# A change to a kernel

A Trainium2 kernel in Tile for eight cores. Each change is traced through the code before it is run; then its result is given, and at the end why.

## The inputs

From the reference program:

~~~python
D_MODEL = 2048
BATCH = 1
SEQ = 256
DEPTH = 1
D_MIX = D_MODEL
ATTN_WIDTH = D_MIX // 2
HGRN_WIDTH = D_MIX - ATTN_WIDTH
ATTN_HEAD_DIM = 128
N_ATTN_HEADS = ATTN_WIDTH // ATTN_HEAD_DIM
HGRN_HEAD_DIM = 128
N_HGRN_HEADS = HGRN_WIDTH // HGRN_HEAD_DIM
IN_COLS = 3 * ATTN_WIDTH + 4 * HGRN_WIDTH
MOBA_BLOCK = 256
MOBA_TOPK = 3
MOBA_Q_BLOCK = 64
HGRN_CHUNK = 64
N_GROUPS = 4
EXPERTS_PER_GROUP = 4
N_EXPERTS = N_GROUPS * EXPERTS_PER_GROUP
TOPK_IN_GROUP = 2
D_EXPERT = D_MODEL // 2
RMS_EPS = 1e-6
kernel_name = "hymba_moba_hgrn2_hmoe_block"
_drawn_inputs = setup_float32
def setup_float32(seed: int = 0) -> dict:
    key = jax.random.key(0)
    ks = jax.random.split(key, 16)
    f32 = jnp.float32
    def nrm(k, shape, scale):
        return jax.random.normal(k, shape, f32) * scale
    return {
        "x": nrm(ks[0], (BATCH, SEQ, D_MODEL), 1.0),
        "norm_mix_g": 1.0 + nrm(ks[1], (DEPTH, D_MODEL), 0.02),
        "w_in": nrm(ks[2], (DEPTH, D_MODEL, IN_COLS), D_MODEL ** -0.5),
        "hgrn_lb_logits": nrm(ks[3], (DEPTH + 1, HGRN_WIDTH), 0.5),
        "hgrn_out_norm_g": 1.0 + nrm(ks[4], (DEPTH, HGRN_HEAD_DIM), 0.02),
        "w_out": nrm(ks[5], (DEPTH, D_MIX, D_MODEL), D_MIX ** -0.5),
        "norm_ffn_g": 1.0 + nrm(ks[6], (DEPTH, D_MODEL), 0.02),
        "w_group_router": nrm(ks[7], (DEPTH, D_MODEL, N_GROUPS), D_MODEL ** -0.5),
        "b_group_router": nrm(ks[8], (DEPTH, N_GROUPS), 0.01),
        "w_expert_router": nrm(ks[9], (DEPTH, N_GROUPS, D_MODEL, EXPERTS_PER_GROUP), D_MODEL ** -0.5),
        "b_expert_router": nrm(ks[10], (DEPTH, N_GROUPS, EXPERTS_PER_GROUP), 0.01),
        "w_gate": nrm(ks[11], (DEPTH, N_EXPERTS, D_MODEL, D_EXPERT), D_MODEL ** -0.5),
        "w_up": nrm(ks[12], (DEPTH, N_EXPERTS, D_MODEL, D_EXPERT), D_MODEL ** -0.5),
        "w_down": nrm(ks[13], (DEPTH, N_EXPERTS, D_EXPERT, D_MODEL), D_EXPERT ** -0.5),
        "final_norm_g": 1.0 + nrm(ks[14], (D_MODEL,), 0.02),
    }
def setup_float32(seed=0):
    import zlib
    import numpy as np
    out = dict(_drawn_inputs(seed))
    spreads = {}
    factors = {'hgrn_out_norm_g': 3.393,
     'b_group_router': 6.41,
     'b_expert_router': 21.365,
     'final_norm_g': 7.759,
     'norm_ffn_g': 4.038}
    for name, (base, spread) in spreads.items():
        noise = np.random.default_rng([zlib.crc32(name.encode()), seed]).standard_normal(out[name].shape)
        drawn = base * np.exp(spread * noise) if base else spread * noise
        out[name] = __import__('jax').numpy.asarray(drawn.astype(out[name].dtype))
    for name, factor in factors.items():
        out[name] = (out[name] * factor).astype(out[name].dtype)
    return out
def setup_inputs():
    return {k: jnp.asarray(v).astype(jnp.bfloat16) for k, v in setup_float32(0).items()}
~~~

## The kernel

This version passes the check below. Parts that the changes do not touch are left out, as marked.

~~~python
import numpy as np
from concourse import mybir, bass
BF = mybir.dt.bfloat16
F16 = mybir.dt.float16
F32 = mybir.dt.float32
U8 = mybir.dt.uint8
U16 = mybir.dt.uint16
I32 = mybir.dt.int32
ALU = mybir.AluOpType
ACTF = mybir.ActivationFunctionType
AX = mybir.AxisListType
N_CORES = 8
T = 256
D = 2048
H = 128
EPS = 1e-6
KT = D // 128
FE = 1024
FT = FE // 128
CAP = 64
INFLIGHT = 4
LASTC = 3
NEG = -1e30
GROUPS = [list(range(N_CORES))]
def input_shard_spec():
    A = ("core_a", "core_b", "hbm")
    return {
        "w_gate": (None, A, None, None),
        "w_up": (None, A, None, None),
        "w_down": (None, A, None, None),
        "hgrn_lb_logits": (None, A),
        "w_group_router": (None, A, None),
        "w_expert_router": (None, None, A, None),
    }
def kernel(tc, ins, outs):
    nc = tc.nc
    vec, act, pool, pe, sp = nc.vector, nc.scalar, nc.gpsimd, nc.tensor, nc.sync
    pid_sp = sp.partition_id()
    pid_v = vec.partition_id()
# ... lines 40 to 48 left out
    NX = T - CAP
    ET = mybir.EngineType
# ... lines 51 to 55 left out
    ):
        def bank(shape, dt=F32):
            return psp.tile(shape, dt, tag="bank", name="bank")
        cco = keep.tile([128, 2], F32, name="cco")
        on = keep.tile([128, 128], BF, name="on")
        idb = keep.tile([128, 128], BF, name="idb")
        id16 = keep.tile([128, 128], F16, name="id16")
        id32 = keep.tile([128, 128], F32, name="id32")
        on32 = keep.tile([128, 128], F32, name="on32")
        us = keep.tile([128, 128], BF, name="us")
        iota = keep.tile([128, T], F16, name="iota")
        rev = keep.tile([128, 4], F32, name="rev")
        epsb = keep.tile([128, 1], F32, name="epsb")
        rv = keep.tile([1, 2048 + 128 + 20], BF, name="rv")
        gb = keep.tile([128, D], BF, name="gb")
        def rsqrt(dst, src):
            act.activation(dst, src, ACTF.Ln, bias=epsb[:, 0:1])
            act.activation(dst, dst, ACTF.Exp, scale=-0.5)
        wmoe = {}
        chain = []
        todo = []
        def sync_after(i, j, why):
            tc.add_manual_dep(
                i.ins, j.ins.name,
                mybir.DependencyInfo(mybir.DependencyClass.Sync, mybir.DependencyReason.DATA),
                reason=why,
            )
        def issue(n, after=None):
            for _ in range(min(n, len(todo))):
                mk, src, *last = todo.pop(0)
                i = sp.dma_start(out=mk(), in_=src)
                if not last:
                    chain.append(i)
                if len(chain) > INFLIGHT:
                    sync_after(i, chain[-1 - INFLIGHT], "bound the loads in flight")
                if after is not None:
                    sync_after(i, after, "leave the DMA engines to this send")
                    after = None
        def load_gu(nm, e, pl):
            src = ins[nm][0, e].rearrange("(k p) f -> p k f", p=128)
            for fp in range(4):
                for kh in range(2):
                    def mk(key=(nm, e, fp, kh), tag=f"{nm}{e}{fp}{kh}"):
                        wmoe[key] = pl.tile([128, 8, 256], BF, name=tag, tag=tag)
                        return wmoe[key][:]
                    todo.append((mk, src[:, 8 * kh:8 * kh + 8, 256 * fp:256 * fp + 256]))
        wz = keep.tile([128, 512], BF, name="wz")
        def warm(n, w=512):
            pw = bank([128, 512])
            for _ in range(n):
                pe.matmul(pw[:, 0:w], lhsT=on[:], rhs=wz[:, 0:w], start=True, stop=True)
        oall = keep.tile([128, 2, 8, T], F16, name="oall")
        wout_d = ins["w_out"][0].rearrange("(a r p) c -> p a r c", a=2, r=8)
        x1mine = keep.tile([128, 2, 256], BF, name="x1mine")
        lgmine = keep.tile([128, 2, 21], F32, name="lgmine")
        lgall = keep.tile([128, 8, 2, 21], F32, name="lgall")
        bias20 = keep.tile([128, 20], F32, name="bias20")
        g2T = keep.tile([128, KT], F32, name="g2T")
        g2c = keep.tile([128, 2], F32, name="g2c")
        with tc.sbuf_pool(name="ph1", bufs=1) as ph:
            wc = ph.tile([128, KT, 384], BF, name="wc", tag="wc")
            hT = ph.tile([128, KT, T], F16, name="hT", tag="hT")
            NL = 8
            kqt = ph.tile([128, 2, NL, T], F16, name="kqt")
            junk = ph.tile([128, 2, D], BF, name="junk", tag="jx")
            sdist = ph.tile([128, 2, T], F32, name="sdist")
            psnd = ph.tile([128, 8, T], F16, name="psnd", tag="psnd")
            prcv = ph.tile([128, 8 * T], F16, name="prcv")
            xt = ph.tile([128, 2, D], BF, name="xt")
            wa = ph.tile([128, KT, 256], BF, name="wa", tag="wa")
            wb = ph.tile([128, KT, 256], BF, name="wb", tag="wb")
            rows = ph.tile([16, 128], BF, name="rows")
# ... lines 128 to 130 left out
            rows2 = ph.tile([18, 128], BF, name="rows2")
# ... lines 132 to 167 left out
            a16 = [ph.tile([128, 128], F16, name=f"a16{i}") for i in range(3)]
            ti = ph.tile([128, 2, 128], I32, name="ti")
# ... lines 170 to 172 left out
            gl = ph.tile([128, 36], F32, name="gl")
            def norm_rows(src, c0, nr):
                pr = bank([128, 18], BF)
                pe.transpose(pr[:, 0:nr], src[0:nr, :], idb[0:nr, 0:nr])
                vec.tensor_copy(gl[:, c0:c0 + nr], pr[:, 0:nr])
# ... lines 178 to 187 left out
            ssq = ph.tile([128, 2], F32, name="ssq")
            rstd = ph.tile([128, 2], F32, name="rstd")
# ... lines 190 to 192 left out
            dg = ph.tile([128, 2, 128], F32, name="dg")
            for n in range(2):
                vec.tensor_scalar(dg[:, n, :], id32[:], rstd[:, n:n + 1], None, ALU.mult)
            rstdB = ph.tile([128, T], F32, name="rstdB")
            norm_rows(rows2, 16, 18)
            lbt = ph.tile([128, 4], F32, name="lbt")
# ... lines 199 to 206 left out
            lvl = ph.tile([128, 8, 128], U8, name="lvl")
# ... lines 208 to 210 left out
            def proj(j, k0, k1):
                for k in range(k0, k1):
                    pe.matmul(pps[j][:], lhsT=wsl[j][:, k, :], rhs=hT[:, k, :], start=(k == 0), stop=(k == KT - 1))
# ... lines 214 to 223 left out
            gnb = ph.tile([128, 148], F32, name="gnb")
# ... lines 225 to 235 left out
            i0 = cc.remote_dma_broadcast_einops(prcv[:].rearrange("p (r f) -> p r f", r=8), psnd[:], remote_sem=s0, rearrange="R p S f -> S p R f")
            cc.wait_inc(s0, i0, acquire=[prcv[:]])
            blkA.__exit__(None, None, None)
            blkB = tc.collective(replica_groups=GROUPS, shared_outs=[oall[:], lgall[:]], sems=3)
            cc = blkB.__enter__()
            wo = ph.tile([128, 2, 8, 256], BF, name="wo", tag="wa")
            wr = ph.tile([128, 5, 2, 4], BF, name="wr")
            g2o = ph.tile([128, 2], BF, name="g2o")
# ... lines 244 to 249 left out
            def got(t, pid, a=0, w=T):
                slot = ((pid + (t + 1)) >> 3).with_bounds(min_val=0, max_val=1) + t
                return prcv[:, bass.ds(slot * T + a, w)]
            wrf = ph.tile([128, 2, 20], F32, name="wrf")
            g2of = ph.tile([128, 2], F32, name="g2of")
            vec.tensor_copy(g2c[:], g2T[:, bass.ds(pid_v * 2, 2)])
            def f32t(nm):
                return ph.tile([128, T], F32, name=nm)
            fl = ph.tile([128, 8, T], F32, name="fl", tag="jx")
            ef, eq, l1, l2, l3, r1, kk, qq = (fl[:, i, :] for i in range(8))
            bc = f32t("bc")
            r2 = ph.tile([128, T], F32, name="r2", tag="r2")
            fc = ph.tile([128, 2, T], F16, name="fc")
            jks = ph.tile([128, 256], BF, name="jks")
# ... lines 264 to 272 left out
            sc = ph.tile([128, 2, T], F32, name="sc")
            mx = ph.tile([128, 2], F32, name="mx")
            sm = ph.tile([128, 2], F32, name="sm")
            pr16 = ph.tile([128, 2, T], F16, name="pr16")
# ... lines 277 to 287 left out
            k16 = ph.tile([128, T], F16, name="k16")
            q16 = ph.tile([128, T], F16, name="q16")
            LV = (1, 2, 3, 4, 5, 6, 7, 0)
            dd = ph.tile([128, NL, T], F32, name="dd", tag="wc")
            ee = ph.tile([128, NL, T], F32, name="ee", tag="hT")
            def hv(a, lv):
                return a.rearrange("p (k h j) -> p k h j", h=2, j=(T >> lv) // 2)
            def decay(i):
                lv = LV[i]
                hb = (T >> lv) // 2
                bv = hv(bc[:], lv)
                mid = bv[:, :, 0, hb - 1:hb].broadcast_to([128, bv.shape[1], hb])
                dv = hv(dd[:, i, :], lv)
                vec.tensor_tensor(dv[:, :, 1, :], bv[:, :, 1, :], mid, ALU.subtract)
                (vec if i % 4 == 0 else pool).tensor_tensor(dv[:, :, 0, :], mid, bv[:, :, 0, :], ALU.subtract)
                if i % 2:
                    act.activation(ee[:, i - 1:i + 1, :], dd[:, i - 1:i + 1, :], ACTF.Exp)
            def scaled(i):
                lv = LV[i]
                vec.tensor_tensor(hv(qt_[:, i, :], lv)[:, :, 1, :], hv(ee[:, i, :], lv)[:, :, 1, :], hv(qq, lv)[:, :, 1, :], ALU.mult)
                (vec if i % 4 == 0 else pool).tensor_tensor(hv(kt_[:, i, :], lv)[:, :, 0, :], hv(ee[:, i, :], lv)[:, :, 0, :], hv(kk, lv)[:, :, 0, :], ALU.mult)
            vv = ph.tile([128, 4, 128], F16, name="vv")
# ... lines 310 to 354 left out
            pT = ph.tile([128, 3, 128], F16, name="pT")
# ... lines 356 to 363 left out
            oa = ph.tile([128, T], F16, name="oa")
# ... lines 365 to 367 left out
            gc = ph.tile([128, 2, H], F32, name="gc", tag="r2")
            eg = ph.tile([128, 2, H], F32, name="eg")
            sg = ph.tile([128, 2, H], F32, name="sg")
            vec.tensor_scalar(gc[:], ptv[:, 4:6, :], -80.0, None, ALU.max)
            act.activation(eg[:], gc[:], ACTF.Exp, scale=-1.0)
            act.activation(eg[:], eg[:], ACTF.Ln, bias=1.0)
            act.activation(eg[:], eg[:], ACTF.Exp, scale=-1.0)
            vec.tensor_tensor(sg[:], ptv[:, 4:6, :], gnb[:, 0:128].unsqueeze(1).broadcast_to([128, 2, H]), ALU.mult)
            for s in range(5, 8):
                score(s)
                warm(1, 256)
            pc = bank([128, 128])
            pe.matmul(pc[:], lhsT=kt_[:, 7, 0:128], rhs=qt_[:, 7, 128:256], start=True, stop=True)
            act.activation(a16[2][:], pc[:], ACTF.Copy)
            por = bank([128, 2, H])
            pe.matmul(por[:, 0, :], lhsT=a16[0][:], rhs=v16[:, 0, :], start=True, stop=True)
            pe.matmul(por[:, 1, :], lhsT=a16[2][:], rhs=v16[:, 0, :], start=True, stop=False)
            pe.matmul(por[:, 1, :], lhsT=a16[1][:], rhs=v16[:, 1, :], start=False, stop=True)
            warm(4)
            vec.tensor_tensor(sg[:], sg[:], eg[:], ALU.mult)
            pool.tensor_copy(g2of[:], g2o[:])
            for j in range(2):
                pool.tensor_scalar(wrf[:, j, :].rearrange("p (a e) -> p a e", e=4), wr[:, :, j, :], g2of[:, j:j + 1], None, ALU.mult)
            ors = ph.tile([128, 2], F32, name="ors")
            on16 = ph.tile([128, 2, H], F16, name="on16")
            for n in range(2):
                act.activation(jks[:, 0:H], por[:, n, :], ACTF.Square, scale=H ** -0.5, accum_out=ors[:, n:n + 1])
            rsqrt(ors[:], ors[:])
            for n in range(2):
                vec.scalar_tensor_tensor(on16[:, n, :], por[:, n, :], ors[:, n:n + 1], sg[:, n, :], ALU.mult, ALU.mult)
            pot = bank([128, 2, 128], F16)
            for n in range(2):
                pe.transpose(pot[:, n, :], on16[:, n, :], id16[:])
            orr = ph.tile([128, T], F16, name="orr")
            ev = vec.tensor_copy(orr[:], pot[:].rearrange("p n t -> p (n t)"))
            i1 = cc.remote_dma_broadcast_einops(oall[:, 1, :, :], orr[:], remote_sem=s1, repeat="R p f -> S p R f")
            issue(3, ev)
            cc.wait_inc(s0, i0, acquire=[oall[:, 0, :, :]])
            cc.wait_inc(s1, i1, acquire=[oall[:, 1, :, :]])
            x1fT = ph.tile([128, 2, 2, 256], F32, name="x1fT", tag="psnd")
            x1f = x1fT[:, 0]
            x1T = x1fT[:, 1].rearrange("p n (j c) -> p n j c", j=2)
            x1p = [bank([128, 256]), bank([128, 256])]
            for a in range(2):
                for n in range(2):
                    for r in range(8):
                        lhs = oall[:, a, r, :].rearrange("p (j n) -> p n j", n=2)[:, n, :]
                        pe.matmul(x1p[n][:], lhsT=lhs, rhs=wo[:, a, r, :], start=(a == 0 and r == 0), stop=(a == 1 and r == 7))
            plg = bank([128, 2, 20])
            ptt = []
            for n in range(2):
                vec.tensor_tensor(x1f[:, n, :], x1p[n][:], xt[:, n, bass.ds(pid_v * 256, 256)], ALU.add)
                ptt.append(bank([128, 2, 128]))
                for j in range(2):
                    pe.transpose(ptt[n][:, j, :], x1f[:, n, :].rearrange("p (c j) -> p j c", j=2)[:, j, :], id32[:])
                act.activation(x1mine[:, n, :], x1f[:, n, :], ACTF.Copy)
            for n in range(2):
                vec.tensor_copy(x1T[:, n, :, :], ptt[n][:])
                act.activation(jks[:], x1f[:, n, :], ACTF.Square, scale=D ** -0.5, accum_out=lgmine[:, n, 20:21])
                for j in range(2):
                    pe.matmul(plg[:, n, :], lhsT=x1T[:, n, j, :], rhs=wrf[:, j, :], start=(j == 0), stop=(j == 1))
            ev = vec.tensor_copy(lgmine[:, :, 0:20], plg[:])
            i3 = cc.remote_dma_broadcast_einops(lgall[:], lgmine[:], remote_sem=s3, repeat="R p n f -> S p R n f")
            issue(7, ev)
            cc.wait_inc(s3, i3, acquire=[lgall[:]])
            blkB.__exit__(None, None, None)
        with tc.sbuf_pool(name="moe", bufs=1, reuse_waits="tile") as mp:
            warm(21)
            hg = mp.tile([128, 8, 256], F16, name="hg")
            blkG = tc.collective(replica_groups=GROUPS, shared_outs=[hg[:]], sems=1)
            cc = blkG.__enter__()
            load_gu("w_up", 1, mp)
            CH = ((0, 512), (512, 512), (1024, 512), (1536, 256), (1792, 256))
            nfree = 0
            for c, (c0, cw) in enumerate(CH):
                fs = FT * 256 // cw
                tiles = {}
                for h in range(2):
                    for e in range(2):
# ... lines 447 to 450 left out
                        def mk(e=e, c=c, h=h, tg=tg, fs=fs, cw=cw, tiles=tiles):
                            if cw == 512 or h == 0:
                                tiles[e] = wgu.tile([128, fs, cw], BF, name=f"wd{e}{c}{h}", tag=tg)
                            w = tiles[e][:] if cw == 512 else tiles[e][:, 4 * h:4 * h + 4, :]
                            for f in range(4):
                                wmoe["w_down", e, c, 4 * h + f] = w[:, f, :]
                            return w
                        todo.append((mk, src[:, 4 * h:4 * h + 4, c0:c0 + cw], *(("last",) if c >= LASTC else ())))
            def mt(nm, *sh):
                return mp.tile([128, *sh], F32, name=nm)
            lgs = mt("lgs", 2, 21)
            vec.tensor_reduce(lgs[:], lgall[:].rearrange("p r n f -> p n f r"), AX.X, ALU.add)
            rs = mt("rs", 2)
            rsqrt(rs[:], lgs[:, :, 20])
            lg = mt("lg", 2, 20)
# ... lines 466 to 471 left out
            def b4(a):
                return a.unsqueeze(3).broadcast_to([128, 2, 4, 4])
            def b2(a):
                return a.unsqueeze(2).broadcast_to([128, 2, 4])
            m1, n1, m2, n2 = (mt(nm, 2, 4) for nm in ("m1", "n1", "m2", "n2"))
            s1_, s2_, el2, c2 = (mt(nm, 2, 4, 4) for nm in ("s1_", "s2_", "el2", "c2"))
            gm, gn_ = mt("gm", 2), mt("gn_", 2)
            gs, ge = mt("gs", 2, 4), mt("ge", 2, 4)
            TT = vec.tensor_tensor
            vec.tensor_reduce(m1[:], lge, AX.X, ALU.max)
            vec.tensor_reduce(gm[:], lgg, AX.X, ALU.max)
            TT(s1_[:], lge, b4(m1[:]), ALU.is_equal)
            TT(gs[:], lgg, b2(gm[:]), ALU.is_equal)
            TT(s1_[:], s1_[:], rev4, ALU.mult)
            TT(gs[:], gs[:], rev2, ALU.mult)
            vec.tensor_reduce(n1[:], s1_[:], AX.X, ALU.max)
            vec.tensor_reduce(gn_[:], gs[:], AX.X, ALU.max)
            TT(s1_[:], s1_[:], b4(n1[:]), ALU.is_equal)
            TT(gs[:], gs[:], b2(gn_[:]), ALU.is_equal)
# ... lines 491 to 496 left out
            TT(s2_[:], s2_[:], rev4, ALU.mult)
            act.activation(ge[:], ge[:], ACTF.Exp)
            act.activation(e2[:], e2[:], ACTF.Exp)
            vec.tensor_reduce(n2[:], s2_[:], AX.X, ALU.max)
            TT(s2_[:], s2_[:], b4(n2[:]), ALU.is_equal)
            TT(c2[:], s1_[:], s2_[:], ALU.add)
            def own(a):
                return a[:].rearrange("p n g e -> p n (g e)")[:, :, bass.ds(pid_v * 2, 2)]
            def ownb(a):
                return a[:, :, bass.ds((pid_v >> 1).with_bounds(min_val=0, max_val=3), 1)].broadcast_to([128, 2, 2])
            selb = mp.tile([128, 3, 16], BF, name="selb")
            vec.memset(selb[:, 0, :], 0.0)
            selv = selb[:].rearrange("p n s -> p (n s)")
            TT(selb[:, 1:3, :].rearrange("p n (g e) -> p n g e", e=4), c2[:], b4(gs[:]), ALU.mult)
            ppos = bank([128, 32])
            pe.matmul(ppos[:], lhsT=us[:], rhs=selv[:, 16:48], start=True, stop=False)
            pe.matmul(ppos[:], lhsT=on[:], rhs=selv[:, 0:32], start=False, stop=True)
            pcnt = bank([128, 16])
            pe.matmul(pcnt[:], lhsT=on[:], rhs=selb[:, 1, :], start=True, stop=False)
            pe.matmul(pcnt[:], lhsT=on[:], rhs=selb[:, 2, :], start=False, stop=True)
            warm(4)
            xs = mp.tile([128, 2, 256], F16, name="xs")
            for n in range(2):
                act.activation(xs[:, n, :], x1mine[:, n, :], ACTF.Copy, scale=rs[:, n:n + 1])
            posa = mp.tile([128, 2, 16], F16, name="posa")
            posf = posa[:].rearrange("p n s -> p (n s)")
            posw = mt("posw", 32)
            vec.tensor_scalar(posw[:], selv[:, 16:48], -1000.0, 1000.0, ALU.mult, ALU.add)
            TT(posf, posw[:], ppos[:], ALU.add)
            gth = mp.tile([128, 2, 8, 256], F16, name="gth", tag="base")
            oh, gsnd = gth[:, 0].rearrange("p (n a) f -> p n (a f)", n=2), gth[:, 1]
            for h in range(2):
                for n in range(2):
                    TT(
                        oh[:, n, h * 512:h * 512 + 512].rearrange("p (e s) -> p e s", s=CAP),
                        iota[:, 0:CAP].unsqueeze(1).broadcast_to([128, 8, CAP]),
                        posa[:, n, h * 8:h * 8 + 8].unsqueeze(2).broadcast_to([128, 8, CAP]), ALU.is_equal)
            evs = []
            for h in range(2):
                for hf in range(2):
# ... lines 537 to 540 left out
                    src = pgt[:].rearrange("p (r s) -> p r s", r=4)
                    if h and hf == 0:
                        vec.tensor_scalar(dst, src, g2c[:, hf:hf + 1], None, ALU.mult)
                    else:
                        ev = act.activation(dst, src, ACTF.Copy, scale=g2c[:, hf:hf + 1])
            (sgt,) = cc.sems
            i0 = cc.remote_dma_broadcast_einops(hg[:], gsnd, remote_sem=sgt, rearrange="R p S f -> S p R f")
            cc.wait_inc(sgt, i0, acquire=[hg[:]])
            blkG.__exit__(None, None, None)
            issue(len(todo), ev)
            hgv = hg[:].rearrange("p r (h s) -> p (r h) s", h=2)
            posm = mt("posm", 2, 2)
            vec.tensor_copy(posm[:], posa[:, :, bass.ds(pid_v * 2, 2)])
            ohm = mp.tile([128, 2, 2, CAP], F16, name="ohm")
            vec.tensor_copy(ohm[:].rearrange("p n e s -> p n (e s)"), oh[:, :, bass.ds(pid_v * 128, 128)])
            pcm = mp.tile([128, 2, 128], F16, name="pcm")
            gw = mt("gw", 2)
# ... lines 558 to 563 left out
            TT(ocmb[:], own(s1_), ownb(w1), ALU.mult)
            TT(oc2[:], own(s2_), ownb(w2), ALU.mult)
            TT(ocmb[:], ocmb[:], oc2[:], ALU.add)
            TT(ocmb[:], ocmb[:], ownb(gs), ALU.mult)
            for n in range(2):
                TT(pcm[:, n, :].rearrange("p (e s) -> p e s", e=2), ohm[:, n], ocmb[:, n, :].unsqueeze(2).broadcast_to([128, 2, CAP]), ALU.mult)
            base = mp.tile([128, 2, D], BF, name="base", tag="base")
            pool.memset(base[:], 0.0)
            vec.tensor_copy(base[:, :, bass.ds(pid_v * 256, 256)], x1mine[:])
            cnti = mp.tile([128, 3], I32, name="cnti")
            vec.tensor_copy(cnti[:, 0:2], pcnt[:, bass.ds(pid_v * 2, 2)])
            vec.tensor_tensor(cnti[:, 2:3], cnti[:, 0:1], cnti[:, 1:2], ALU.max)
            hid = mp.tile([128, 2, FT, CAP], BF, name="hid")
            for e in range(2):
                gu = []
                for nm in ("w_gate", "w_up"):
                    pgu = bank([128, FT, CAP])
                    for f in range(FT):
                        for k in range(KT):
                            pe.matmul(pgu[:, f, :], lhsT=wmoe[nm, e, f // 2, k // 8][:, k % 8, f % 2 * 128:f % 2 * 128 + 128], rhs=hgv[:, k, e * CAP:(e + 1) * CAP],
                                      start=(k == 0), stop=(k == KT - 1))
                    gu.append(pgu)
                    if e == 0 and nm == "w_gate":
                        pct = bank([128, 2, 128], F16)
                        for n in range(2):
                            pe.transpose(pct[:, n, :], pcm[:, n, :], id16[:])
                        cT = mp.tile([128, 2, 128], F16, name="cT")
                        vec.tensor_copy(cT[:], pct[:])
                    if nm == "w_gate":
                        sl_ = mp.tile([128, FT, CAP], F32, name="silu", tag="silu")
                        vec.tensor_scalar(sl_[:], pgu[:], -80.0, None, ALU.max)
                        act.activation(sl_[:], sl_[:], ACTF.Exp, scale=-1.0)
                        act.activation(sl_[:], sl_[:], ACTF.Ln, bias=1.0)
                        act.activation(sl_[:], sl_[:], ACTF.Exp, scale=-1.0)
                        vec.tensor_tensor(sl_[:], pgu[:], sl_[:], ALU.mult)
                if e == 0:
                    for i in range(4):
                        pgb = bank([128, 512])
                        pe.matmul(pgb[:], lhsT=on[0:1, :], rhs=rv[0:1, i * 512:(i + 1) * 512], start=True, stop=True)
                        act.activation(gb[:, i * 512:(i + 1) * 512], pgb[:], ACTF.Copy)
                vec.tensor_tensor(hid[:, e], sl_[:], gu[1][:], ALU.mult)
            def overflow(op):
                x1all = op.tile([128, 8, 2, 256], BF, name="x1all")
                for r in range(8):
                    cs = slice(r * 256, r * 256 + 256)
                    xr = op.tile([128, 2, 256], BF, name="xr", tag="xr")
                    pool.dma_start(out=xr[:], in_=x_d[:, :, cs])
                    p = [bank([128, 256]), bank([128, 256])]
                    for a in range(2):
                        w = op.tile([128, 8, 256], BF, name="wx", tag="xw_down")
                        pool.dma_start(out=w[:], in_=wout_d[:, a, :, cs])
                        for n in range(2):
                            for k in range(8):
                                lhs = oall[:, a, k, :].rearrange("p (j n) -> p n j", n=2)[:, n, :]
                                pe.matmul(p[n][:], lhsT=lhs, rhs=w[:, k, :], start=(a == 0 and k == 0), stop=(a == 1 and k == 7))
                    for n in range(2):
                        vec.tensor_tensor(x1all[:, r, n, :], p[n][:], xr[:, n, :], ALU.add)
                for e in range(2):
                    pgx = op.tile([128, 2, NX], F16, name="pgx", tag="pgx")
                    pcx = op.tile([128, 2, NX], F16, name="pcx", tag="pcx")
                    for n in range(2):
                        vec.tensor_scalar(pgx[:, n, :], iota[:, CAP:T], posm[:, n, e:e + 1], rs[:, n:n + 1], ALU.is_equal, ALU.mult)
                        vec.tensor_scalar(pcx[:, n, :], iota[:, CAP:T], posm[:, n, e:e + 1], ocmb[:, n, e:e + 1], ALU.is_equal, ALU.mult)
                    hgx = op.tile([128, KT, NX], F16, name="hgx", tag="hgx")
                    for k in range(KT):
                        pgt = bank([128, NX])
                        for n in range(2):
                            pe.matmul(pgt[:], lhsT=x1all[:, k // 2, n, k % 2 * 128:k % 2 * 128 + 128], rhs=pgx[:, n, :], start=(n == 0), stop=(n == 1))
                        vec.tensor_scalar(hgx[:, k, :], pgt[:], g2T[:, k:k + 1], None, ALU.mult)
                    pcT = op.tile([128, 2, 2, 128], F16, name="pcT", tag="pcT")
                    pa = bank([128, 2, 128], F16)
                    pb = bank([64, 2, 128], F16)
                    for n in range(2):
                        pe.transpose(pa[:, n, :], pcx[:, n, 0:128], id16[:])
                        pe.transpose(pb[:, n, :], pcx[:, n, 128:NX], id16[:])
                    vec.tensor_copy(pcT[:, 0], pa[:])
                    vec.tensor_copy(pcT[0:64, 1], pb[:])
                    hidx = op.tile([128, FT, NX], BF, name="hidx", tag="hidx")
                    for f in range(FT):
                        ps = []
                        for nm in ("w_gate", "w_up"):
                            w = op.tile([128, KT, 128], BF, name="wx", tag="x" + nm)
                            pool.dma_start(out=w[:], in_=ins[nm][0, e].rearrange("(k p) f -> p k f", p=128)[:, :, f * 128:f * 128 + 128])
                            p = bank([128, NX])
                            for k in range(KT):
                                pe.matmul(p[:], lhsT=w[:, k, :], rhs=hgx[:, k, :], start=(k == 0), stop=(k == KT - 1))
                            ps.append(p)
                        t = op.tile([128, NX], F32, name="tx", tag="tx")
                        vec.tensor_scalar(t[:], ps[0][:], -80.0, None, ALU.max)
                        act.activation(t[:], t[:], ACTF.Exp, scale=-1.0)
                        act.activation(t[:], t[:], ACTF.Ln, bias=1.0)
                        act.activation(t[:], t[:], ACTF.Exp, scale=-1.0)
                        vec.tensor_tensor(t[:], ps[0][:], t[:], ALU.mult)
                        vec.tensor_tensor(hidx[:, f, :], ps[1][:], t[:], ALU.mult)
                    for c in range(8):
                        cs = slice(c * 256, c * 256 + 256)
                        w = op.tile([128, FT, 256], BF, name="wx", tag="xw_down")
                        pool.dma_start(out=w[:], in_=ins["w_down"][0, e].rearrange("(k p) d -> p k d", p=128)[:, :, cs])
                        yx = op.tile([128, 2, 256], BF, name="yx", tag="yx")
                        for h, m in ((0, 128), (1, 64)):
                            py = bank([m, 256])
                            for f in range(FT):
                                pe.matmul(py[:], lhsT=hidx[:, f, h * 128:h * 128 + m], rhs=w[:, f, :], start=(f == 0), stop=(f == FT - 1))
                            vec.tensor_copy(yx[0:m, h, :], py[:])
                        for n in range(2):
                            po = bank([128, 256])
                            pe.matmul(po[:], lhsT=pcT[:, 0, n, :], rhs=yx[:, 0, :], start=True, stop=False)
                            pe.matmul(po[:], lhsT=pcT[0:64, 1, n, :], rhs=yx[0:64, 1, :], start=False, stop=True)
                            vec.tensor_tensor(base[:, n, cs], base[:, n, cs], po[:], ALU.add)
            cnt = nc.values_load(cnti[0:1, 2:3], min_val=0, max_val=T, skip_runtime_bounds_check_because="a count of the 256 tokens")
            with tc.If(cnt > CAP):
                with tc.sbuf_pool(name="ovf", bufs=1) as op:
                    overflow(op)
            tp_ = tc.sbuf_pool(name="tail", bufs=1, reuse_waits="tile")
            tp = tp_.__enter__()
            def tt(nm, *sh):
                return tp.tile([128, *sh], F32, name=nm)
            NCH = len(CH)
            selm = tp.tile([128, 2, 32], BF, name="selm")
            selw = tt("selw", 16)
            vec.tensor_reduce(selw[:], idb[:].rearrange("p (r a) -> p a r", a=16), AX.X, ALU.add)
            vec.memset(selm[:], 0.0)
            for n in range(2):
                vec.tensor_copy(selm[:, n, 16 * n:16 * n + 16], selw[:])
            snd = [tp.tile([128, 2, cw], BF, name=f"snd{c}") for c, (c0, cw) in enumerate(CH)]
            rcv = [tp.tile([128, 2, cw], BF, name=f"rcv{c}") for c, (c0, cw) in enumerate(CH)]
            own_ = [tp.tile([32, cw + 2], U16, name=f"own{c}") for c, (c0, cw) in enumerate(CH)]
            fin = [tp.tile([128, 2, cw + 2], U16, name=f"fin{c}") for c, (c0, cw) in enumerate(CH)]
            ssf = tt("ssf", 2)
            jk = [tp.tile([32, 512], BF, name=f"jk{i}") for i in range(2)]
            cc2 = tc.collective(replica_groups=GROUPS, shared_outs=[t[:] for t in rcv + fin], sems=2 * NCH)
            cc = cc2.__enter__()
            sa, sg_ = cc.sems[:NCH], cc.sems[NCH:]
            prs = {}
            def reduce_mm(c):
                c0, cw = CH[c]
                prs[c] = [bank([32, cw])[:], bank([64, cw])[32:64, :]]
                for n in range(2):
                    for i in range(2):
                        pe.matmul(prs[c][i], lhsT=selm[:, n, :], rhs=rcv[c][:, n, :], start=(n == 0), stop=(n == 1))
            def reduce_work(c):
                c0, cw = CH[c]
                act.activation(jk[c % 2][:, 0:cw], prs[c][0], ACTF.Square, scale=D ** -0.5, accum_out=own_[c][:, cw:cw + 2].bitcast(F32))
                vec.tensor_tensor(own_[c][:, 0:cw].bitcast(BF), prs[c][1], gb[32:64, c0:c0 + cw], ALU.mult)
            def reduce_send(c):
                i0 = cc.remote_dma_broadcast_einops(fin[c][:], own_[c][:], remote_sem=sg_[c], repeat="R (n a) f -> S (R a) n f", sizes={"n": 2, "a": 16})
                cc.wait_inc(sg_[c], i0, acquire=[fin[c][:]])
            def sumsq(c):
                cw = CH[c][1]
                part = fin[c][:, :, cw:cw + 2].bitcast(F32).rearrange("p n a -> p (n a)")
                if c == 0:
                    vec.tensor_copy(ssf[:], part)
                else:
                    vec.tensor_tensor(ssf[:], ssf[:], part, ALU.add)
            pys = {}
            def down(c, part):
                c0, cw = CH[c]
                hw = cw // 2
                if part == 0:
                    pys[c] = [bank([128, hw]), bank([128, hw])]
                for f in range(4 * part, 4 * part + 4):
                    for h in range(2):
                        for e in range(2):
                            pe.matmul(pys[c][h][e * 64:(e + 1) * 64, :], lhsT=hid[:, e, f, :], rhs=wmoe["w_down", e, c, f][:, h * hw:h * hw + hw],
                                      start=(f == 0), stop=(f == FT - 1))
            yvs = {}
            def evac(c):
                c0, cw = CH[c]
                yvs[c] = tp.tile([128, cw], BF, name="yv", tag=f"yv{c % 2}")
                hw = cw // 2
                act.activation(yvs[c][:, 0:hw], pys[c][0][:], ACTF.Copy)
                vec.tensor_copy(yvs[c][:, hw:cw], pys[c][1][:])
            def send(c):
                c0, cw = CH[c]
                po = [bank([128, cw]) for _ in range(2)]
                pe.matmul(po[1][:], lhsT=idb[:], rhs=base[:, 1, c0:c0 + cw], start=True, stop=False)
                pe.matmul(po[1][:], lhsT=cT[:, 1, :], rhs=yvs[c][:], start=False, stop=True)
                pe.matmul(po[0][:], lhsT=cT[:, 0, :], rhs=yvs[c][:], start=True, stop=True)
                act.activation(snd[c][:, 1, :], po[1][:], ACTF.Copy)
                vec.tensor_tensor(snd[c][:, 0, :], po[0][:], base[:, 0, c0:c0 + cw], ALU.add)
                i0 = cc.remote_dma_broadcast_einops(rcv[c][:], snd[c][:], remote_sem=sa[c], rearrange="R (S a) n f -> S (R a) n f")
                cc.wait_inc(sa[c], i0, acquire=[rcv[c][:]])
            for c in range(5):
                down(c, 0)
                if c >= 2:
                    reduce_mm(c - 2)
                down(c, 1)
# ... lines 751 to 764 left out
            for c in range(5):
                sumsq(c)
            cc2.__exit__(None, None, None)
            tot = tt("tot", 2)
            rsqrt(tot[:], ssf[:])
            res = mp.tile([128, 2, D], BF, name="res", tag="base")
            for n in range(2):
                for c, (c0, cw) in enumerate(CH):
                    if c < 3:
                        vec.tensor_scalar(res[:, n, c0:c0 + cw], fin[c][:, n, 0:cw].bitcast(BF), tot[:, n:n + 1], None, ALU.mult)
                    else:
                        act.activation(res[:, n, c0:c0 + cw], fin[c][:, n, 0:cw].bitcast(BF), ACTF.Copy, scale=tot[:, n:n + 1])
# ... lines 777 to 781 left out
~~~

## The check

Each version is built for the chip and then run in the instruction-level simulator with its race detector on. The run must end, and the outputs must be finite and agree with the reference within bounds. A version can fail by a data race, a semaphore race, a deadlock, NaN or inf, wrong values, a read of memory that it has not written, or a refusal by the build. The simulator fills memory that was never written with NaN and refuses most reads of bytes that still belong to an earlier tile. Tile gives a tile its slot at its first write; tiles of one tag take their slots in the order in which the code first writes them, while other ready work may be reordered; a deadlock over slots is found when the kernel is built.

## Change 1, to the kernel above

~~~diff
--- before.py
+++ after.py
@@ -80,13 +80,13 @@
                 mybir.DependencyInfo(mybir.DependencyClass.Sync, mybir.DependencyReason.DATA),
                 reason=why,
             )
-        def issue(n, after=None):
+        def issue(n, after=None, bound=True):
             for _ in range(min(n, len(todo))):
                 mk, src, *last = todo.pop(0)
                 i = sp.dma_start(out=mk(), in_=src)
                 if not last:
                     chain.append(i)
-                if len(chain) > INFLIGHT:
+                if bound and len(chain) > INFLIGHT:
                     sync_after(i, chain[-1 - INFLIGHT], "bound the loads in flight")
                 if after is not None:
                     sync_after(i, after, "leave the DMA engines to this send")
@@ -401,7 +401,7 @@
             orr = ph.tile([128, T], F16, name="orr")
             ev = vec.tensor_copy(orr[:], pot[:].rearrange("p n t -> p (n t)"))
             i1 = cc.remote_dma_broadcast_einops(oall[:, 1, :, :], orr[:], remote_sem=s1, repeat="R p f -> S p R f")
-            issue(3, ev)
+            issue(4, ev)
             cc.wait_inc(s0, i0, acquire=[oall[:, 0, :, :]])
             cc.wait_inc(s1, i1, acquire=[oall[:, 1, :, :]])
             x1fT = ph.tile([128, 2, 2, 256], F32, name="x1fT", tag="psnd")
@@ -428,7 +428,7 @@
                     pe.matmul(plg[:, n, :], lhsT=x1T[:, n, j, :], rhs=wrf[:, j, :], start=(j == 0), stop=(j == 1))
             ev = vec.tensor_copy(lgmine[:, :, 0:20], plg[:])
             i3 = cc.remote_dma_broadcast_einops(lgall[:], lgmine[:], remote_sem=s3, repeat="R p n f -> S p R n f")
-            issue(7, ev)
+            issue(6, ev)
             cc.wait_inc(s3, i3, acquire=[lgall[:]])
             blkB.__exit__(None, None, None)
         with tc.sbuf_pool(name="moe", bufs=1, reuse_waits="tile") as mp:
@@ -456,6 +456,9 @@
                                 wmoe["w_down", e, c, 4 * h + f] = w[:, f, :]
                             return w
                         todo.append((mk, src[:, 4 * h:4 * h + 4, c0:c0 + cw], *(("last",) if c >= LASTC else ())))
+            base = mp.tile([128, 2, D], BF, name="base", tag="base")
+            pool.memset(base[:], 0.0)
+            vec.tensor_copy(base[:, :, bass.ds(pid_v * 256, 256)], x1mine[:])
             def mt(nm, *sh):
                 return mp.tile([128, *sh], F32, name=nm)
             lgs = mt("lgs", 2, 21)
@@ -523,7 +526,7 @@
             posw = mt("posw", 32)
             vec.tensor_scalar(posw[:], selv[:, 16:48], -1000.0, 1000.0, ALU.mult, ALU.add)
             TT(posf, posw[:], ppos[:], ALU.add)
-            gth = mp.tile([128, 2, 8, 256], F16, name="gth", tag="base")
+            gth = mp.tile([128, 2, 8, 256], F16, name="gth", tag="gth")
             oh, gsnd = gth[:, 0].rearrange("p (n a) f -> p n (a f)", n=2), gth[:, 1]
             for h in range(2):
                 for n in range(2):
@@ -547,7 +550,11 @@
             i0 = cc.remote_dma_broadcast_einops(hg[:], gsnd, remote_sem=sgt, rearrange="R p S f -> S p R f")
             cc.wait_inc(sgt, i0, acquire=[hg[:]])
             blkG.__exit__(None, None, None)
-            issue(len(todo), ev)
+            issue(4, ev, bound=False)
+            warm(13)
+            cnti = mp.tile([128, 3], I32, name="cnti")
+            vec.tensor_copy(cnti[:, 0:2], pcnt[:, bass.ds(pid_v * 2, 2)])
+            vec.tensor_tensor(cnti[:, 2:3], cnti[:, 0:1], cnti[:, 1:2], ALU.max)
             hgv = hg[:].rearrange("p r (h s) -> p (r h) s", h=2)
             posm = mt("posm", 2, 2)
             vec.tensor_copy(posm[:], posa[:, :, bass.ds(pid_v * 2, 2)])
@@ -567,43 +574,8 @@
             TT(ocmb[:], ocmb[:], ownb(gs), ALU.mult)
             for n in range(2):
                 TT(pcm[:, n, :].rearrange("p (e s) -> p e s", e=2), ohm[:, n], ocmb[:, n, :].unsqueeze(2).broadcast_to([128, 2, CAP]), ALU.mult)
-            base = mp.tile([128, 2, D], BF, name="base", tag="base")
-            pool.memset(base[:], 0.0)
-            vec.tensor_copy(base[:, :, bass.ds(pid_v * 256, 256)], x1mine[:])
-            cnti = mp.tile([128, 3], I32, name="cnti")
-            vec.tensor_copy(cnti[:, 0:2], pcnt[:, bass.ds(pid_v * 2, 2)])
-            vec.tensor_tensor(cnti[:, 2:3], cnti[:, 0:1], cnti[:, 1:2], ALU.max)
-            hid = mp.tile([128, 2, FT, CAP], BF, name="hid")
-            for e in range(2):
-                gu = []
-                for nm in ("w_gate", "w_up"):
-                    pgu = bank([128, FT, CAP])
-                    for f in range(FT):
-                        for k in range(KT):
-                            pe.matmul(pgu[:, f, :], lhsT=wmoe[nm, e, f // 2, k // 8][:, k % 8, f % 2 * 128:f % 2 * 128 + 128], rhs=hgv[:, k, e * CAP:(e + 1) * CAP],
-                                      start=(k == 0), stop=(k == KT - 1))
-                    gu.append(pgu)
-                    if e == 0 and nm == "w_gate":
-                        pct = bank([128, 2, 128], F16)
-                        for n in range(2):
-                            pe.transpose(pct[:, n, :], pcm[:, n, :], id16[:])
-                        cT = mp.tile([128, 2, 128], F16, name="cT")
-                        vec.tensor_copy(cT[:], pct[:])
-                    if nm == "w_gate":
-                        sl_ = mp.tile([128, FT, CAP], F32, name="silu", tag="silu")
-                        vec.tensor_scalar(sl_[:], pgu[:], -80.0, None, ALU.max)
-                        act.activation(sl_[:], sl_[:], ACTF.Exp, scale=-1.0)
-                        act.activation(sl_[:], sl_[:], ACTF.Ln, bias=1.0)
-                        act.activation(sl_[:], sl_[:], ACTF.Exp, scale=-1.0)
-                        vec.tensor_tensor(sl_[:], pgu[:], sl_[:], ALU.mult)
-                if e == 0:
-                    for i in range(4):
-                        pgb = bank([128, 512])
-                        pe.matmul(pgb[:], lhsT=on[0:1, :], rhs=rv[0:1, i * 512:(i + 1) * 512], start=True, stop=True)
-                        act.activation(gb[:, i * 512:(i + 1) * 512], pgb[:], ACTF.Copy)
-                vec.tensor_tensor(hid[:, e], sl_[:], gu[1][:], ALU.mult)
             def overflow(op):
-                x1all = op.tile([128, 8, 2, 256], BF, name="x1all")
+                x1all = gth[:].rearrange("p a b c -> p (a b c)").bitcast(BF).rearrange("p (r n c) -> p r n c", r=8, n=2)
                 for r in range(8):
                     cs = slice(r * 256, r * 256 + 256)
                     xr = op.tile([128, 2, 256], BF, name="xr", tag="xr")
@@ -674,6 +646,36 @@
             with tc.If(cnt > CAP):
                 with tc.sbuf_pool(name="ovf", bufs=1) as op:
                     overflow(op)
+            issue(len(todo))
+            hid = mp.tile([128, 2, FT, CAP], BF, name="hid")
+            for e in range(2):
+                gu = []
+                for nm in ("w_gate", "w_up"):
+                    pgu = bank([128, FT, CAP])
+                    for f in range(FT):
+                        for k in range(KT):
+                            pe.matmul(pgu[:, f, :], lhsT=wmoe[nm, e, f // 2, k // 8][:, k % 8, f % 2 * 128:f % 2 * 128 + 128], rhs=hgv[:, k, e * CAP:(e + 1) * CAP],
+                                      start=(k == 0), stop=(k == KT - 1))
+                    gu.append(pgu)
+                    if e == 0 and nm == "w_gate":
+                        pct = bank([128, 2, 128], F16)
+                        for n in range(2):
+                            pe.transpose(pct[:, n, :], pcm[:, n, :], id16[:])
+                        cT = mp.tile([128, 2, 128], F16, name="cT")
+                        vec.tensor_copy(cT[:], pct[:])
+                    if nm == "w_gate":
+                        sl_ = mp.tile([128, FT, CAP], F32, name="silu", tag="silu")
+                        vec.tensor_scalar(sl_[:], pgu[:], -80.0, None, ALU.max)
+                        act.activation(sl_[:], sl_[:], ACTF.Exp, scale=-1.0)
+                        act.activation(sl_[:], sl_[:], ACTF.Ln, bias=1.0)
+                        act.activation(sl_[:], sl_[:], ACTF.Exp, scale=-1.0)
+                        vec.tensor_tensor(sl_[:], pgu[:], sl_[:], ALU.mult)
+                if e == 0:
+                    for i in range(4):
+                        pgb = bank([128, 512])
+                        pe.matmul(pgb[:], lhsT=on[0:1, :], rhs=rv[0:1, i * 512:(i + 1) * 512], start=True, stop=True)
+                        act.activation(gb[:, i * 512:(i + 1) * 512], pgb[:], ACTF.Copy)
+                vec.tensor_tensor(hid[:, e], sl_[:], gu[1][:], ALU.mult)
             tp_ = tc.sbuf_pool(name="tail", bufs=1, reuse_waits="tile")
             tp = tp_.__enter__()
             def tt(nm, *sh):
@@ -685,7 +687,8 @@
             vec.memset(selm[:], 0.0)
             for n in range(2):
                 vec.tensor_copy(selm[:, n, 16 * n:16 * n + 16], selw[:])
-            snd = [tp.tile([128, 2, cw], BF, name=f"snd{c}") for c, (c0, cw) in enumerate(CH)]
+            snda = mp.tile([128, 2 * D], BF, name="snd", tag="gth")
+            snd = [snda[:, 2 * c0:2 * c0 + 2 * cw].rearrange("p (n f) -> p n f", n=2) for c0, cw in CH]
             rcv = [tp.tile([128, 2, cw], BF, name=f"rcv{c}") for c, (c0, cw) in enumerate(CH)]
             own_ = [tp.tile([32, cw + 2], U16, name=f"own{c}") for c, (c0, cw) in enumerate(CH)]
             fin = [tp.tile([128, 2, cw + 2], U16, name=f"fin{c}") for c, (c0, cw) in enumerate(CH)]
@@ -741,7 +744,7 @@
                 pe.matmul(po[0][:], lhsT=cT[:, 0, :], rhs=yvs[c][:], start=True, stop=True)
                 act.activation(snd[c][:, 1, :], po[1][:], ACTF.Copy)
                 vec.tensor_tensor(snd[c][:, 0, :], po[0][:], base[:, 0, c0:c0 + cw], ALU.add)
-                i0 = cc.remote_dma_broadcast_einops(rcv[c][:], snd[c][:], remote_sem=sa[c], rearrange="R (S a) n f -> S (R a) n f")
+                i0 = cc.remote_dma_broadcast_einops(rcv[c][:], snd[c], remote_sem=sa[c], rearrange="R (S a) n f -> S (R a) n f")
                 cc.wait_inc(sa[c], i0, acquire=[rcv[c][:]])
             for c in range(5):
                 down(c, 0)
~~~

### Trace

1. Hunks in order.
 - `issue` gains `bound=True`; it gates the `chain[-1 - INFLIGHT]` edge.
 - `issue(3, ev)` becomes `issue(4, ev)`, and `issue(7, ev)` becomes `issue(6, ev)`; both draw on `todo`.
 - `base`, its memset and its `x1mine` copy move up to before the router arithmetic.
 - `gth` gets its own tag "gth" instead of sharing "base".
 - `issue(len(todo), ev)` becomes `issue(4, ev, bound=False)`, followed by `warm(13)` (one PSUM bank) and the moved `cnti`.
 - The expert gate/up block moves behind the `tc.If`, after a new `issue(len(todo))`.
 - `x1all` becomes a bf16 view of `gth` instead of an `op` tile.
 - The five `snd` tiles become slices of one `snda` in `mp`, tag "gth"; `send` passes `snd[c]` without `[:]`.

2. Load counts. 3 + 7 = 10 before and 4 + 6 = 10 after, so the entries popped before `moe` opens are the same set. Each `load_gu` appends 4 * 2 = 8 entries. Inside `moe`, `load_gu("w_up", 1, mp)` appends 8, then the `w_down` loop appends 5 * 2 * 2 = 20. Does any of the four loads issued before the If take a slot that only matmuls behind the If would free? That would be a cycle: load, If, matmul, load. The list is FIFO (`todo.pop(0)`) and the eight `w_up` entries precede every `w_down` entry, so the four are at latest `w_up` 1 entries 0 to 3. Those have tags `w_up1{fp}{kh}` of their own. No `w_down` load precedes the If, whatever was left over earlier.

3. Loads after the If. `issue(len(todo))` issues the other `w_up` 1 loads and then the 20 `w_down` loads. Lines 447 to 450, which choose `tg`, are left out. If those tags reuse gate/up slots, the releasing matmuls stand behind the If, as these loads do, and the weights those matmuls need are earlier in the SP order. The old code also put every load ahead of every expert matmul in program order. The relative order of loads and matmuls is therefore unchanged, and the If precedes both.

4. Chain indices. The four unbounded loads are still appended to `chain`. For the next load, itself at -1, `chain[-5]` is the first of those four, already issued. For a "last" load (chunks 3 and 4) nothing is appended, so `chain[-5]` stays fixed at an earlier load. Every edge points backwards. `after=ev` lands on the first of the four only; `ev` is the last activation of the gather evacuation, also earlier. No cycle comes from edges that all point backwards.

5. `base` early. `pool.memset(base[:], 0.0)` writes SBUF on GpSimd, which is allowed. The copy then reads `x1mine`, a `keep` tile written by `act.activation(x1mine[:, n, :], ...)` in phase 1, before `moe`. `pid_v * 256` reaches at most 1792, so the slice ends at 2048. Between this and `send`, only `overflow` touches `base`, and its add still follows. With tag "base" now holding `base` then `res`, could `res` overwrite live `base`? `res` is written after `sumsq(4)`, and its slot is released by all accessors of `base`, the five `send` calls included.

6. `gth`, `x1all`, `snda` shapes. `gth` is [128, 2, 8, 256] F16 = 8192 bytes a partition. The flat view has 4096 elements; bitcast to BF keeps 2 bytes; `r=8, n=2` leaves c = 256. All later dims stay within the partition row. `x1all[:, r, n, :]` and `x1all[:, k // 2, n, ...]` index the same shape as before. `snda` has 2 * 2048 = 4096 BF elements = 8192 bytes. Slices: chunk 0 is 0:1024, chunk 1 is 1024:2048, chunk 2 is 2048:3072, chunk 3 is 3072:3584, chunk 4 is 3584:4096; they are disjoint and fill the tile.

7. Does `x1all` overwrite bytes still in use? The lower half `oh` is last read in the printed code by the `ohm` copy, above the If. The upper half `gsnd` is the source of the remote send `i0`. `wait_inc(sgt, i0, acquire=[hg[:]])` covers arrivals, not by itself the end of this core's read. The view keeps the handle of `gth`, so the vector write in `overflow` conflicts with the recorded read of `gsnd` and is ordered behind it. The old code leaned on the same recorded read when `base` took the slot from `gth`. Within `overflow`, all eight r trips fill `x1all` before the e loop reads it, so no unwritten byte is read through it.

8. `snda` after `gth`. Its first write is in `send(0)`, behind the If; the release of `gth` collects the send, the `ohm` copy and the accesses inside the If. Is any access of `gth` traced later than that write? The printed tail has none. In `send(c)` both halves n = 0 and n = 1 are written (VectorE and ScalarE) before `i0` reads `snd[c]`; a later chunk writes a disjoint slice. Should tracking be coarse, writes would wait for an earlier send, and that send's completion does not depend on a later local chunk.

9. Names used by `overflow` at its earlier place: `posm`, `rs`, `ocmb`, `g2T`, `iota`, `id16`, `oall`, `base` and `gth` are all written above the call. It does not use `hid`, `cT`, `gb` or `hgv`. The moved expert block reads `hg`, `pcm`, `id16`, `on`, `rv` and `wmoe`; every `wmoe` key it needs exists once `issue(len(todo))` has run. `hid`, `cT` and `gb` are next read in `down`, `send` and `reduce_work`, still later.

10. `cnti` and PSUM. `pcnt` was finished by its second matmul and is now read earlier; the vector engine may read PSUM, and there is one PSUM input. `warm(13)` takes one bank, writes it with matmuls from `on` and `wz`, and nothing reads it. Around the If no printed bank is awaiting a reader behind it: `pgu`, `pct` and `pgb` are all first written afterwards. The Trainium skill's PSUM page forbids two engines in one bank and quadrant at once; each `bank` is a separate tile here, and Tile orders accesses within a tile.

11. Space. `mp` gains 8192 bytes for "gth"; `op` loses `x1all`, 8 * 2 * 256 * 2 = 8192; the tail loses `snd`, 3 * 2048 + 2 * 1024 = 8192. The sums `mp` + `ovf` and `mp` + `tail` are level. `hid` (2048), `silu` (2048), `cT` (512) and the late `w_up` tiles now get first writes after `ovf` has closed. If those bytes lie over `ovf`, they were used only inside the If, which precedes them. Whether the pool is laid out before that is not printed; neither reading raises the peak.

12. Collective order. `blkG` still exits before the If, and `cc2` still enters after it with the same `rcv` and `fin` and the same 2 * 5 semaphores. Cores may differ in taking the overflow branch, but no collective instruction is inside it; a slow core only delays the others' waits. No wait or increment was added or dropped.

13. Weighing: no step reached a fault. The riskiest new access is the `x1all` write over `gsnd` while the gather's send may still be reading it; the line that closes it is `x1all = gth[:]...`, which keeps the access on the tile whose read by `i0` is recorded. What remains uncertain is the left-out tag choice and pool growth after a nested pool. The forecast is that the version passes.

Verdict before the run: it passes the check (chance of passing: 77 in 100).

### Result

The version passed the check.

## Why change 1 passed

A near version deadlocked:

~~~text
concourse.bass_interp.DeadlockException: Deadlock detected!
Tile wd000_870 (needed by I-871, InstDMACopy from kernel.py::86) is waiting for a slot of tag 'w_gate000' of pool 'wgu' (bufs=1); all of that tag's slots are held by w_gate000_166.
If the tiles on a line above must be live at the same time, raise bufs= for their tag or give some of them another tag.
Core 0, ins I-873, InstDMACopy from kernel.py::86 deadlocked waiting for instruction I-871, InstDMACopy from kernel.py::86 to start in instruction I-873
Core 0, ins I-875, InstDMACopy from kernel.py::86 deadlocked waiting for instruction I-873, InstDMACopy from kernel.py::86 to start in instruction I-875
[cut]
~~~

From that version to this one:

~~~diff
--- before.py
+++ after.py
@@ -81,5 +81,5 @@
                 reason=why,
             )
-        def issue(n, after=None):
+        def issue(n, after=None, bound=True):
             for _ in range(min(n, len(todo))):
                 mk, src, *last = todo.pop(0)
@@ -87,5 +87,5 @@
                 if not last:
                     chain.append(i)
-                if len(chain) > INFLIGHT:
+                if bound and len(chain) > INFLIGHT:
                     sync_after(i, chain[-1 - INFLIGHT], "bound the loads in flight")
                 if after is not None:
@@ -551,5 +551,5 @@
             cc.wait_inc(sgt, i0, acquire=[hg[:]])
             blkG.__exit__(None, None, None)
-            issue(len(todo), ev)
+            issue(4, ev, bound=False)
             warm(13)
             cnti = mp.tile([128, 3], I32, name="cnti")
@@ -647,4 +647,5 @@
                 with tc.sbuf_pool(name="ovf", bufs=1) as op:
                     overflow(op)
+            issue(len(todo))
             hid = mp.tile([128, 2, FT, CAP], BF, name="hid")
             for e in range(2):
~~~

The likeliest break was a slot cycle across the `tc.If`. The change moves the expert matmuls, which read the gate/up weights, behind it. A `w_down` load that reuses a weight's slot can start only after those matmuls release it.

The near version kept `issue(len(todo), ev)` ahead of the If, so its `w_down` loads were written before it. Its message shows the result: `wd000_870`, needed by I-871, waits for the one slot of tag `w_gate000` in pool `wgu` (bufs=1), held by `w_gate000_166`. I-873 then waits for I-871, and I-875 for I-873. The message does not name the If; the diff supplies that half of the cycle. Tile schedules an If as a discrete unit, `tc.manual_schedule` keeps each engine's written order in this kernel, the releasing matmuls stand behind the If in both versions, and the lines that differ move the `w_down` loads behind it too. The other difference, `bound=False`, only drops edges to earlier loads, so it does not free the slot.

Here `issue(4, ev, bound=False)` takes four entries. The list is FIFO and eight `w_up` 1 entries precede every `w_down` entry, so no `w_down` load is among them. `issue(len(todo))` behind the If issues the rest, in the same region as the matmuls.

The kernel before the change also had `issue(len(todo), ev)`, but its expert matmuls came before the If, so no If separated load from release.

The rule comes from the message, Tile's handling of If and the written order that `tc.manual_schedule` keeps.

On a chip. No chip run of this version is shown, and a pass in the simulator leaves that open.

The trace in hindsight. The forecast was right. Step 2 decided it: it asked whether a load ahead of the If takes "a slot that only matmuls behind the If would free", and counted 8 `w_up` entries ahead of 20 `w_down` entries, with four popped. Step 3 placed the remaining loads with the matmuls.



Step 13 ranked the `x1all` write over `gsnd` as the riskiest access, where the near run shows the slot cycle to be. Step 3 rested on the left-out choice of `tg`; the message confirms that `wd000` uses tag `w_gate000`. Step 11 guessed at pool layout; the pass settles that the build found space. The pass also settles, for the simulator only, the order of the `x1all` writes in step 7 if the overflow arm ran, which is not shown.

To carry over. Under `tc.manual_schedule`, when work that releases a tag's slots moves behind a Tile `If`, check that every load needing one of those slots moves behind it too, counting what the queue pops before the If.
